# A change to a kernel

A Trainium2 kernel in Tile. Each change is traced through the code before it is run; then its result is given, and at the end why.

## The inputs

From the reference program:

~~~python
D_MODEL = 1024
BATCH = 1
SEQ = 128
DEPTH = 4
DEC_BATCH = 1
DEC_SEQ = 512
PAST_LEN = 128
GRID_W = 64
N_MIXERS = 4
N_FNET = (DEPTH + 3) // 4
N_ATTN = (DEPTH + 2) // 4
N_POOL = (DEPTH + 1) // 4
N_GMLP = DEPTH // 4
N_GROUPS = 4
GROUP_W = D_MODEL // N_GROUPS
HEAD_DIM = 128
N_Q_HEADS = D_MODEL // HEAD_DIM
N_KV_HEADS = 2
Q_PER_KV = N_Q_HEADS // N_KV_HEADS
Q_W = N_Q_HEADS * HEAD_DIM
KV_W = N_KV_HEADS * HEAD_DIM
QKV_W = Q_W + 2 * KV_W
Q_BLOCK = 128
ROPE_THETA = 10000.0
POOL_HALF = (1, 2, 4, 8)
CHUNK = 128
GMLP_W = 2 * D_MODEL
GMLP_GROUPS = 4
GMLP_GW = GMLP_W // GMLP_GROUPS
D_FF = ((8 * D_MODEL // 3 + 127) // 128) * 128
ALPHA = (2 * DEPTH) ** 0.25
BETA = (8 * DEPTH) ** -0.25
LN_EPS = 1e-6
kernel_name = "hybrid_diffusion_prefix_trunk_step"
F32 = jnp.float32
~~~

The reference program's inputs, by name, type and shape:

~~~text
x_prompt: float32 [1, 128, 1024]
x_sample: float32 [1, 512, 1024]
cache_k: float32 [1, 1, 128, 2, 128]
cache_v: float32 [1, 1, 128, 2, 128]
c: float32 [1, 1024]
c_ctx: float32 [1024]
w_mod: float32 [4, 1024, 6144]
b_mod: float32 [4, 6144]
ln_g: float32 [4, 2, 1024]
ln_b: float32 [4, 2, 1024]
ffn_w_up: float32 [4, 1024, 5632]
ffn_conv_w: float32 [4, 3, 2816]
ffn_conv_b: float32 [4, 2816]
ffn_w_down: float32 [4, 2816, 1024]
fnet_w_o: float32 [1, 1024, 1024]
attn_w_qkv: float32 [1, 1024, 1536]
attn_q_norm: float32 [1, 128]
attn_k_norm: float32 [1, 128]
attn_w_o: float32 [1, 1024, 1024]
pool_w: float32 [1, 4, 256, 256]
pool_scale: float32 [1, 1024]
gmlp_w_in: float32 [1, 1024, 4096]
gmlp_b_in: float32 [1, 4096]
gmlp_ln_g: float32 [1, 2048]
gmlp_ln_b: float32 [1, 2048]
gmlp_w_s: float32 [1, 4, 128, 128]
gmlp_b_s: float32 [1, 4, 128]
gmlp_w_o: float32 [1, 2048, 1024]
~~~

## The kernel

This version passes the check below. Parts that the changes do not touch are left out, as marked.

~~~python
import math
import types
from contextlib import ExitStack
import numpy as np
import concourse.bass as bass
import concourse.tile as tile
from concourse import mybir
F32 = mybir.dt.float32
F32R = mybir.dt.float32r
AF = mybir.ActivationFunctionType
ALU = mybir.AluOpType
AX = mybir.AxisListType
D = 1024
NK = 8
TS = 512
TP = 128
T = TS + TP
DEPTH = 4
DFF = 2816
NJ = DFF // 128
ALPHA = (2 * DEPTH) ** 0.25
EPS = 1e-6
EPS_POST = EPS / (ALPHA * ALPHA)
NQ = 8
NKV = 2
POOL_HALF = (1, 2, 4, 8)
NGRP = 4
GMW = 2 * D
HALVES = ((0, 256), (256, 640), (0, 384), (384, 640))
HW = 384
SEGS = (((0, 256, 0),), ((256, 512, 0), (512, 640, 1)), ((0, 384, 0),), ((384, 512, 0), (512, 640, 1)))
FFN_CHUNKS = ((0, 7), (7, 14), (14, 22))
SKEW = 7
HOLD = 0
KEEP = 4
PE_SUMS = False
MOD32 = (2, 0)
MODP = (1, 3)
HSKEW = 10
LAG = 2
VSKEW = 2
NORM_ACT = 0
BAND_RANGE = ((0, 136), (120, 264), (248, 392), (376, 512), (512, 640))
BAND_KIND = (0, 1, 1, 2, 3)
LNT = 7
BG = 1.0
LN_A = (1, 4, 3, 2, 1, 5, 4)
LN_B = (1, 9, 0, 0, 0, 0, 1, 9)
LN_P = (1, 1) + 20 * (2,)
V_LNG = 0
V_LNB = V_LNG + DEPTH * 2 * NK
V_BMOD = V_LNB + DEPTH * 2 * NK
V_CW = V_BMOD + DEPTH * 48
V_CB = V_CW + DEPTH * 3 * NJ
V_PS = V_CB + DEPTH * NJ
V_BU = V_PS + NK
V_QG = V_BU + 16
V_KG = V_QG + 1
V_C = V_KG + 1
V_CC = V_C + NK
V_GG = V_CC + NK
V_GB = V_GG + 16
V_N = V_GB + 16
def steps(g, n):
    for _ in range(n):
        next(g, None)
class Kern:
    def __init__(self, ctx, tc, a, upto=None, dbg=None):
        self.tc, self.nc, self.a = tc, tc.nc, a
        self.upto, self.dbg = upto, dbg
        self.n = 0
        P = lambda name, bufs, **kw: ctx.enter_context(tc.tile_pool(name=name, bufs=bufs, **kw))
        self.cp = P("cp", 1)
        self.actp = P("actp", 16)
        self.hlp = P("hlp", 6)
        self.rawp = P("rawp", 4)
        self.tmpp = P("tmpp", 5)
        self.smp = P("smp", 2)
        PS = bass.MemoryType.PSUM
        self.mmp = P("mmp", 4, space=PS)
        self.bcp = P("bcp", 3, space=PS)
        self.stp = P("stp", 1, space=PS)
    def nm(self, s):
        self.n += 1
        return f"{s}{self.n}"
    def act(self, shape=(128, 2, T), dt=F32R):
        return self.actp.tile(list(shape), dt, tag="act", name=self.nm("act"))
    def tmp(self, shape, dt=F32):
        return self.tmpp.tile(list(shape), dt, tag="tmp", name=self.nm("tmp"))
    def raw(self, shape):
        return self.rawp.tile(list(shape), F32, tag="raw", name=self.nm("raw"))
    def small(self, tag, shape, bufs=2):
        return self.smp.tile(list(shape), F32, tag=tag, name=self.nm(tag), bufs=bufs)
    def mm(self, shape=(128, 512)):
        return self.mmp.tile(list(shape), F32, tag="mm", name=self.nm("mm"))
    def bc(self, shape=(128, 512)):
        return self.bcp.tile(list(shape), F32, tag="bc", name=self.nm("bc"))
    def st(self, shape):
        return self.stp.tile(list(shape), F32, tag="st", name=self.nm("st"))
    def load(self, dst, src):
        self.nc.sync.dma_start(dst, src)
    def unit(self, src, shape, e=None):
        nc = self.nc
        r = self.raw(shape)
        self.load(r, src)
        hl = self.hlp.tile([128, 2] + list(shape[1:]), F32R, tag="hl", name=self.nm("hl"))
        nc.scalar.copy(hl[:, 0], r)
        (e or nc.vector).tensor_sub(hl[:, 1], r, hl[:, 0])
        return hl
    def split(self, dst, src):
        self.nc.scalar.copy(dst[:, 0], src)
        self.nc.vector.tensor_sub(dst[:, 1], src, dst[:, 0])
    def mm3(self, out, lhs, rhs, start, stop):
        t = self.nc.tensor
        t.matmul(out, lhs[0], rhs[0], start=start, stop=False)
        t.matmul(out, lhs[0], rhs[1], start=False, stop=False)
        t.matmul(out, lhs[1], rhs[0], start=False, stop=stop)
    def vec(self, col, n=1):
        return self.vecs[:, col:col + n]
    def consts(self):
        nc, a = self.nc, self.a
        cp = self.cp
        self.vecs = cp.tile([128, V_N], F32, name="vecs")
        self.load(self.vecs, a["vecs"])
        idt = self.raw([128, 128])
        self.load(idt, a["ident"])
        self.identr = cp.tile([128, 128], F32R, name="identr")
        nc.scalar.copy(self.identr, idt)
        self.ident = self.identr[:, :].bitcast(F32)
        self.onesD = cp.tile([128, 1], F32, name="onesD")
        nc.vector.memset(self.onesD, 1.0 / D)
        self.onesH = cp.tile([128, 1], F32, name="onesH")
        nc.vector.memset(self.onesH, 1.0 / 128)
        self.mhalf = cp.tile([128, 8], F32, name="mhalf")
        nc.vector.memset(self.mhalf, -0.5)
        self.x = cp.tile([128, NK, T], F32, name="x")
        self.cond = cp.tile([128, NK, 2], F32, name="cond")
        nc.scalar.activation(self.cond[:, :, 0], self.vec(V_C, NK), AF.Silu)
        nc.scalar.activation(self.cond[:, :, 1], self.vec(V_CC, NK), AF.Silu)
        self.condr = cp.tile([128, NK, 4], F32R, name="condr")
        nc.scalar.copy(self.condr[:, :, 0:2], self.cond)
        nc.vector.tensor_sub(self.condr[:, :, 2:4], self.cond, self.condr[:, :, 0:2])
        self.sel = cp.tile([4, 2], F32, name="sel")
        nc.vector.tensor_add(self.sel, self.ident[0:4, 0:2], self.ident[0:4, 2:4])
        self.cbc = cp.tile([128, 2, D], F32, name="cbc")
        self.aps = [cp.tile([128, T + 3], F32, name=f"ap{i}") for i in range(2)]
        self.bgq, self.bgf = [], 0.0
        self.mod = [cp.tile([128, 6, NK, 2], F32, name=f"mod{i}") for i in range(DEPTH)]
    def cond_rows(self):
        nc = self.nc
        for g in range(2):
            for i in range(2):
                ps = self.mm()
                for k in range(4):
                    nc.tensor.matmul(ps[:, 128 * k:128 * k + 128], self.cond[:, 4 * i + k, g:g + 1].to_broadcast([128, 128]),
                                     self.ident, start=True, stop=True)
                nc.scalar.copy(self.cbc[:, g, 512 * i:512 * i + 512], ps)
    def mod_post(self, L, ft, n, ps):
        nc = self.nc
        ch, kt = divmod(ft, NK)
        dst = self.mod[L][:, ch, kt:kt + n, :]
        nc.vector.tensor_tensor(out=dst, in0=ps, in1=self.vec(V_BMOD + 48 * L + ft, n).unsqueeze(2)
                                .to_broadcast([128, n, 2]), op=ALU.add)
        if ch in (1, 4):
            nc.vector.tensor_scalar(out=dst, in0=dst, scalar1=1.0, scalar2=None, op0=ALU.add)
        elif ch in (2, 5):
            nc.vector.tensor_scalar(out=dst, in0=dst, scalar1=1.0 / ALPHA, scalar2=None, op0=ALU.mult)
    def mod_mv(self, fb, pool=()):
        nc = self.nc
        ps = self.st([4, 512])
        for i in range(4):
            if fb in MOD32:
                u = self.raw_unit(self.a["wmod0"][fb, i], [128, 2, 512])
                for k in range(2):
                    nc.tensor.matmul(ps[0:2, :], self.cond[:, 2 * i + k, :], u[:, k], start=(i == 0 and k == 0),
                                     stop=(i == 3 and k == 1))
                if i < 3:
                    yield
                continue
            u = self.unit(self.a["wmod0"][fb, i], [128, 2, 512], nc.gpsimd if i in pool else None)
            for k in range(2):
                for p in range(2):
                    nc.tensor.matmul(ps, self.condr[:, 2 * i + k, :], u[:, p, k], start=(i == 0 and k == 0 and p == 0),
                                     stop=(i == 3 and k == 1 and p == 1))
            if i < 3:
                yield
        n = 2 if fb in MOD32 else 4
        sb = self.tmp([4, 512])
        nc.vector.tensor_copy(sb[0:n, :], ps[0:n, :])
        pt = self.bc([128, 4, 2])
        for i in range(4):
            nc.tensor.matmul(pt[:, i, :], sb[0:n, 128 * i:128 * i + 128], self.ident[0:2, 0:2] if n == 2 else self.sel,
                             start=True, stop=True)
        self.mod_post(0, 4 * fb, 4, pt)
        yield
    def mod_dve(self, L, f0, f1):
        nc = self.nc
        acc = self.small("macc", [128, 16, 2, 2], bufs=1)[:, 0:f1 - f0]
        for f in range(f0, f1):
            r = self.raw([128, D])
            self.load(r, self.a["wmod"][L - 1, f] if L else self.a["wmodg"][f - 40])
            for i in range(2):
                sl = slice(512 * i, 512 * i + 512)
                for g in range(2):
                    nc.vector.scalar_tensor_tensor(out=self.bc(), in0=r[:, sl], scalar=1.0, in1=self.cbc[:, g, sl],
                                                   op0=ALU.mult, op1=ALU.mult, accum_out=acc[:, f - f0, g, i:i + 1])
                yield
        nc.vector.tensor_add(acc[:, :, :, 0], acc[:, :, :, 0], acc[:, :, :, 1])
        for f in range(f0, f1, NK):
            self.mod_post(L, f, NK, acc[:, f - f0:f - f0 + NK, :, 0])
    def bg(self, n):
        self.bgf += n
        n = int(self.bgf)
        self.bgf -= n
        while n > 0 and self.bgq:
            try:
                next(self.bgq[0])
                n -= 1
            except StopIteration:
                self.bgq.pop(0)
    def bg_all(self):
        while self.bgq:
            self.bg(100)
    def m(self, L, ch, kt, g):
        return self.mod[L][:, ch, kt, g:g + 1]
    def sums_new(self, half, pe=False):
        w = HALVES[half][1] - HALVES[half][0]
        S = types.SimpleNamespace(first=None, last=None, pool=True, st=None, nt=w // 128, n=0)
        if pe:
            S.st = self.mm([128, 2, 3])
        elif w <= 256:
            t = self.tmp([128, 2, w])
            S.s = (t[:, 0], t[:, 1])
        else:
            S.s = (self.tmp([128, w]), self.tmp([128, w]))
        return S
    def sums_mm(self, S, q, x, n=None):
        for t in range(S.nt):
            self.nc.tensor.matmul(S.st[:, q, t:t + 1], x[:, 128 * t:128 * t + 128], self.onesD,
                                  start=n is None or n + q + t == 0, stop=n is None or (n, q, t) == (NK - 1, 1, S.nt - 1))
    def sums_add(self, S, z, t=None, scale=None, bias=None, pool=True):
        nc = self.nc
        src, kw = (z, {}) if t is None else (t, dict(scale=scale, bias=bias))
        n, S.n = S.n, S.n + 1
        if n == 0 and S.st is None:
            nc.scalar.activation(S.s[1], src, AF.Square, **kw)
            S.first, S.pool = z, pool
            return
        sq = self.small("lnt", [128, z.shape[1]], LNT)
        nc.scalar.activation(sq, src, AF.Square, **kw)
        if S.st is not None:
            self.sums_mm(S, 0, z, n)
            self.sums_mm(S, 1, sq, n)
            return
        nc.gpsimd.tensor_add(S.s[0], z, S.s[0] if n > 1 else S.first)
        self.sums_end(S)
        S.last = sq
    def sums_end(self, S):
        if S.last is not None:
            (self.nc.gpsimd if S.pool else self.nc.vector).tensor_add(S.s[1], S.s[1], S.last)
            S.last = None
    def ln_stats(self, S, half, eps):
        nc, v = self.nc, self.nc.vector
        a, b = HALVES[half]
        st = S.st
        if st is None:
            S.pool = False
            self.sums_end(S)
            S.st = st = self.st([128, 2, 3])
            for q in range(2):
                self.sums_mm(S, q, S.s[q])
        cv = self.small("lnv", [128, 2, 3])
        w = self.small("lnw", [128, 3])
        n = slice(0, S.nt)
        v.tensor_copy(cv[:, 0, n], st[:, 0, n])
        nc.scalar.activation(w[:, n], st[:, 0, n], AF.Square)
        v.tensor_sub(w[:, n], st[:, 1, n], w[:, n])
        v.tensor_scalar(out=w[:, n], in0=w[:, n], scalar1=0.0, scalar2=eps, op0=ALU.max, op1=ALU.add)
        nc.gpsimd.tensor_tensor(out=cv[:, 1, n], in0=w[:, n], in1=self.mhalf[:, n], op=ALU.pow)
        yield
        out = []
        for i in range(2):
            if b - a > 256:
                ps = self.bc()
            elif i == 0:
                both = self.bc()
                ps = both[:, 0:256]
            else:
                ps = both[:, 256:512]
            for t in range(S.nt):
                nc.tensor.matmul(ps[:, 128 * t:128 * t + 128], cv[:, i, t:t + 1].to_broadcast([128, 128]), self.ident,
                                 start=True, stop=True)
            out.append(ps[:, 0:b - a])
        yield out
    def ln1(self, MU, R, L, which, half, k, S=None):
        nc = self.nc
        a, b = HALVES[half]
        z = self.x[:, k, a:b]
        scale = self.vec(V_LNG + 16 * L + 8 * which + k)
        bias = self.vec(V_LNB + 16 * L + 8 * which + k)
        t = self.small("lnt", [128, b - a], LNT)
        nc.vector.tensor_sub(t, z, MU)
        nc.vector.tensor_mul(t, t, R)
        nc.scalar.activation(z, t, AF.Identity, scale=scale, bias=bias)
        if S is not None:
            self.sums_add(S, z, t, scale, bias, pool=False)
    def ln2(self, MU, R, L, ch, half, k, box):
        nc = self.nc
        a, b = HALVES[half]
        t = self.small("lnt", [128, b - a], LNT)
        nc.vector.tensor_sub(t, self.x[:, k, a:b], MU)
        nc.vector.tensor_mul(t, t, R)
        hf = box.get("hf")
        if hf is not None:
            dst = hf[k // 2][:, k % 2, a:b]
        elif half == 0:
            dst = box["h32"][:, k, :]
        else:
            dst = t
        for s0, s1, g in SEGS[half]:
            sl = slice(s0 - a, s1 - a)
            nc.scalar.activation(dst[:, sl], t[:, sl], AF.Identity, scale=self.m(L, ch + 1, k, g), bias=self.m(L, ch, k, g))
        if half == 1 and hf is None:
            h = box["h"][k]
            nc.scalar.copy(h[:, 0, a:b], t)
            (nc.gpsimd if k % 2 else nc.vector).tensor_sub(h[:, 1, a:b], t, h[:, 0, a:b])
    def late(self, box):
        a, b = HALVES[0]
        for k in range(NK):
            self.split(box["h"][k][:, :, a:b], box["h32"][:, k, :])
    def evac(self, ps, L, ch, m, half, gate=None):
        nc = self.nc
        a, _ = HALVES[half]
        for s0, s1, g in SEGS[half]:
            sc = self.m(L, ch, m, g) if gate is None else gate[:, m, g:g + 1]
            nc.vector.scalar_tensor_tensor(out=self.x[:, m, s0:s1], in0=ps[:, s0 - a:s1 - a], scalar=sc,
                                           in1=self.x[:, m, s0:s1], op0=ALU.mult, op1=ALU.add)
    def project(self, gs, units, L, ch, after, fill=None, halves=(0, 1)):
        ws = {}
        for half in halves:
            S = self.sums_new(half)
            first = half == halves[0]
            a, b = HALVES[half]
            for m in (range(NK) if first else range(NK - 1, -1, -1)):
                if first or m < NK - KEEP:
                    ws[m] = units(m)
                ps = self.mm([128, b - a])
                n = len(gs)
                for i in range(n):
                    self.mm3(ps, ws[m](i), (gs[i][:, 0, a:b], gs[i][:, 1, a:b]), i == 0, i == n - 1)
                if first and fill is not None:
                    fill()
                self.evac(ps, L, ch, m, half)
                self.sums_add(S, self.x[:, m, a:b])
                if not first:
                    i = NK - 1 - m
                    steps(ln, LN_A[i] if i < len(LN_A) else 0)
            if first:
                ln = after(half, S)
        steps(ln, 99)
        after(half, S)
    def new_h(self):
        return [self.act() for _ in range(NK)]
    def up_mm(self, hs, w, half):
        a, b = HALVES[half]
        ps = self.mm([128, b - a])
        for k in range(NK):
            self.mm3(ps, (w[:, 0, k], w[:, 1, k]), (hs[k][:, 0, a:b], hs[k][:, 1, a:b]), k == 0, k == NK - 1)
        return ps
    def up_mm32(self, h32, w):
        a, b = HALVES[0]
        ps = self.mm([128, b - a])
        for k in range(NK):
            self.nc.tensor.matmul(ps, w[:, k, :], h32[:, k, :], start=k == 0, stop=k == NK - 1)
        return ps
    def raw_unit(self, src, shape=(128, NK, 128)):
        r = self.raw(shape)
        self.load(r, src)
        return r
    def ffn_a(self, ap, ps, half):
        nc = self.nc
        if half == 0:
            nc.scalar.copy(ap[:, 1:257], ps)
        else:
            nc.scalar.copy(ap[:, 257:513], ps[:, 0:256])
            nc.scalar.copy(ap[:, 514:642], ps[:, 256:384])
    def ffn_g(self, L, j, ap, bA, bB):
        nc = self.nc
        cw = lambda i: self.vec(V_CW + (3 * L + i) * NJ + j)
        c = self.tmp([128, T])
        segs = ((slice(0, 512), 0), (slice(512, 640), 513))
        for sl, o in segs:
            n = sl.stop - sl.start
            nc.scalar.activation(c[:, sl], ap[:, o:o + n], AF.Identity, scale=cw(0), bias=self.vec(V_CB + L * NJ + j))
            for i in (1, 2):
                nc.vector.scalar_tensor_tensor(out=c[:, sl], in0=ap[:, o + i:o + i + n], scalar=cw(i), in1=c[:, sl],
                                               op0=ALU.mult, op1=ALU.add)
        nc.scalar.activation(c, c, AF.Gelu_apprx_tanh)
        g = self.tmp([128, T])
        nc.vector.tensor_mul(g[:, 0:256], c[:, 0:256], bA)
        nc.vector.tensor_mul(g[:, 256:640], c[:, 256:640], bB)
        o = self.act()
        self.split(o, g)
        return o
    def pads(self):
        for ap in self.aps:
            for c in (0, 513, 642):
                self.nc.gpsimd.memset(ap[:, c:c + 1], 0.0)
    def ffn_pre(self, L, box):
        nc, a = self.nc, self.a
        self.pads()
        box["held"], box["kept"] = [], {}
        for j in range(SKEW):
            t = self.act([128, 2, 256], F32)
            if j == SKEW - HOLD:
                self.late(box)
            for q in range(2):
                if j < SKEW - HOLD:
                    ps = self.up_mm32(box["h32"], self.raw_unit(a["wup"][L, 2 * j + q]))
                else:
                    w = box["kept"][j, q] = self.unit(a["wup"][L, 2 * j + q], [128, NK, 128])
                    ps = self.up_mm(box["h"], w, 0)
                nc.scalar.copy(t[:, q], ps)
                yield
            box["held"].append(t)
        if HOLD == 0:
            self.late(box)
    def ffn(self, L, box, side, after):
        nc, a = self.nc, self.a
        hs, held = box["h"], box["held"]
        gs = {}
        def wu(i):
            return self.unit(a["wup"][L, i], [128, NK, 128])
        def skew():
            for j in range(SKEW - 1, -1, -1):
                t = held[j]
                wa, wb = [box["kept"][j, q] if j >= SKEW - HOLD else wu(2 * j + q) for q in range(2)]
                ap = self.aps[j % 2]
                self.ffn_a(ap, t[:, 0], 0)
                self.ffn_a(ap, self.up_mm(hs, wa, 1), 1)
                self.bg(1)
                bB = self.up_mm(hs, wb, 1)
                self.bg(1)
                gs[j] = self.ffn_g(L, j, ap, t[:, 1], bB)
        def up(j):
            wa, wb = wu(2 * j), wu(2 * j + 1)
            ap = self.aps[j % 2]
            self.ffn_a(ap, self.up_mm(hs, wa, 0), 0)
            self.bg(BG)
            self.ffn_a(ap, self.up_mm(hs, wa, 1), 1)
            self.bg(BG)
            bA = self.up_mm(hs, wb, 0)
            self.bg(BG)
            bB = self.up_mm(hs, wb, 1)
            self.bg(BG)
            gs[j] = self.ffn_g(L, j, ap, bA, bB)
        def down_unit(k0, k1):
            def f(m):
                w = self.unit(a["wdn"][L, m, :, k0:k1, :], [128, k1 - k0, 128])
                return lambda i: (w[:, 0, i], w[:, 1, i])
            return f
        def down(k0, k1, last):
            us = down_unit(k0, k1)
            g = [gs[j] for j in range(k0, k1)]
            if last:
                self.project(g, us, L, 5, after, halves=(2, 3) if L in (1, 3) else (0, 1))
                return
            for m in range(NK):
                w = us(m)
                for half in range(2):
                    x0, x1 = HALVES[half]
                    ps = self.mm([128, x1 - x0])
                    for i in range(k1 - k0):
                        self.mm3(ps, w(i), (g[i][:, 0, x0:x1], g[i][:, 1, x0:x1]), i == 0, i == k1 - k0 - 1)
                    self.evac(ps, L, 5, m, half)
                    self.bg(BG)
        if L == 0:
            self.bgq.append(self.mod_dve(0, 40, 48))
        pend = None
        for ci, (k0, k1) in enumerate(FFN_CHUNKS):
            if ci == 0:
                skew()
            for j in range(max(k0, SKEW), k1):
                up(j)
                side(j)
                if pend is not None and j == k0:
                    down(*pend, False)
                    pend = None
            pend = (k0, k1)
        self.bg_all()
        down(*pend, True)
    def boundary(self, L, which, box, pre=None):
        def ln(half, S):
            st = self.ln_stats(S, half, EPS_POST)
            next(st)
            yield
            MU, R = next(st)
            yield
            if L == DEPTH - 1 and which == 1:
                a, b = HALVES[half]
                for k in range(NK):
                    self.ln1(MU, R, L, which, half, k)
                    self.load(self.a["y"][:, k, a:b], self.x[:, k, a:b])
                    yield
                return
            nL, ch = (L, 3) if which == 0 else (L + 1, 0)
            if half in (0, 2):
                if which == 1 and nL == 2:
                    box["hf"] = [self.act([128, 2, T], F32) for _ in range(NK // 2)]
                else:
                    box["h"] = self.new_h()
                    box["h32"] = self.hlp.tile([128, NK, 256], F32, tag="hl", name=self.nm("h32"))
            S = self.sums_new(half, PE_SUMS and (L, which) in ((1, 1), (2, 0)))
            for k in range(NK):
                self.ln1(MU, R, L, which, half, k, S)
                yield
            st = self.ln_stats(S, half, EPS)
            next(st)
            yield
            MU, R = next(st)
            yield
            for k in range(NK):
                self.ln2(MU, R, nL, ch, half, k, box)
                yield
        def after(half, S):
            g = ln(half, S)
            if half in (0, 2):
                return g
            for i, _ in enumerate(pre(box) if pre is not None else ()):
                sched = LN_P if half == 3 else LN_B
                steps(g, sched[i] if i < len(sched) else 0)
            steps(g, 99)
        return after
    def fnet(self, after):
        nc, a = self.nc, self.a
        def mods(*fbs):
            for fb in fbs:
                yield from self.mod_mv(fb, MODP)
        xn = [[self.act([128, 5, 256]) for _ in range(2)] for _ in range(NGRP)]
        xts = [self.act([128, D], F32) for _ in range(5)]
        m20 = mods(2, 0)
        for t in range(5):
            self.load(xts[t], a["xtok"][:, t, :])
            steps(m20, 1)
        for t in range(5):
            xt = xts[t]
            bs = self.small("bs", [128, 2, 6])
            nc.vector.bn_stats(bs[:, 0, :], xt[:, 0:512])
            nc.vector.bn_stats(bs[:, 1, :], xt[:, 512:1024])
            mv = self.small("mv", [128, 2])
            nc.vector.bn_aggr(mv, bs)
            r = self.small("r0", [128, 2])
            nc.vector.tensor_scalar(out=r[:, 0:1], in0=mv[:, 1:2], scalar1=EPS, scalar2=None, op0=ALU.add)
            nc.gpsimd.tensor_tensor(out=r[:, 1:2], in0=r[:, 0:1], in1=self.mhalf[:, 0:1], op=ALU.pow)
            nc.vector.tensor_scalar(out=xt, in0=xt, scalar1=mv[:, 0:1], scalar2=r[:, 1:2],
                                    op0=ALU.subtract, op1=ALU.mult)
            for g in range(NGRP):
                sl = slice(256 * g, 256 * g + 256)
                nc.scalar.copy(xn[g][0][:, t, :], xt[:, sl])
                (nc.gpsimd if g % 2 else nc.vector).tensor_sub(xn[g][1][:, t, :], xt[:, sl], xn[g][0][:, t, :])
        F = [self.unit(a["dft_t"][:, 2 * i:2 * i + 2, :], [128, 2, 512]) for i in range(2)]
        Fp = self.unit(a["dft_p"], [128, 128])
        o, A = [], {}
        def seq(g):
            A[g] = []
            for kt in range(2):
                k = 2 * g + kt
                sl = slice(128 * kt, 128 * kt + 128)
                ps = self.mm()
                for t in range(4):
                    self.mm3(ps, (xn[g][0][:, t, sl], xn[g][1][:, t, sl]),
                             (F[t // 2][:, 0, t % 2], F[t // 2][:, 1, t % 2]), t == 0, t == 3)
                pp = self.bc([128, 128])
                self.mm3(pp, (xn[g][0][:, 4, sl], xn[g][1][:, 4, sl]), (Fp[:, 0], Fp[:, 1]), True, True)
                at = self.tmp([128, T])
                sc = [self.m(0, 1, k, i) for i in range(2)]
                nc.scalar.activation(at[:, 0:257], ps[:, 0:257], AF.Identity, scale=sc[0])
                nc.scalar.activation(at[:, 257:322], pp[:, 0:65], AF.Identity, scale=sc[1])
                nc.scalar.activation(at[:, 322:577], ps[:, 257:512], AF.Identity, scale=sc[0])
                nc.scalar.activation(at[:, 577:640], pp[:, 65:128], AF.Identity, scale=sc[1])
                for c, gr, n in ((0, 0, TS), (257, 1, TP)):
                    nc.vector.scalar_tensor_tensor(out=at[:, c:c + 1], in0=self.m(0, 0, k, gr), scalar=math.sqrt(n),
                                                   in1=at[:, c:c + 1], op0=ALU.mult, op1=ALU.add)
                hl = self.act()
                self.split(hl, at)
                A[g].append(hl)
        def feat(g):
            Ag = A.pop(g)
            for lt in range(2):
                ls = slice(128 * lt, 128 * lt + 128)
                out = self.tmp([128, T])
                P, Q = self.mm(), self.mm()
                for kt in range(2):
                    self.mm3(P[:, 0:322], (CS[:, 0, 0, kt, ls], CS[:, 1, 0, kt, ls]),
                             (Ag[kt][:, 0, 0:322], Ag[kt][:, 1, 0:322]), kt == 0, kt == 1)
                for kt in range(2):
                    self.mm3(Q[:, 0:318], (CS[:, 0, 1, kt, ls], CS[:, 1, 1, kt, ls]),
                             (Ag[kt][:, 0, 322:640], Ag[kt][:, 1, 322:640]), kt == 0, kt == 1)
                qs = self.small("lnt", [128, 318], LNT)
                nc.scalar.copy(qs, Q[:, 0:318])
                for base, n, p0, q0 in ((0, TS, 0, 0), (512, TP, 257, 255)):
                    h = n // 2
                    p1, q = P[:, p0 + 1:p0 + h], qs[:, q0:q0 + h - 1]
                    nc.vector.tensor_copy(out[:, base:base + h + 1:h], P[:, p0:p0 + h + 1:h])
                    nc.vector.tensor_sub(out[:, base + 1:base + h], p1, q)
                    nc.vector.tensor_add(out[:, base + h + 1:base + n][:, ::-1], p1, q)
                hl = self.act()
                self.split(hl, out)
                o.append(hl)
        steps(m20, 8)
        seq(0)
        m31 = mods(3, 1)
        steps(m31, 3)
        seq(1)
        steps(m31, 5)
        CS = self.unit(a["dft_c"], [128, 2, 2, 256])
        feat(0)
        m45 = mods(4, 5)
        seq(2)
        steps(m45, 2)
        feat(1)
        steps(m45, 2)
        seq(3)
        nc.vector.tensor_copy(self.x[:, 0, 0:2], A[2][0][:, 0, 0:2].bitcast(F32))
        self.load(self.x, a["xT"])
        steps(m45, 2)
        feat(2)
        steps(m45, 2)
        feat(3)
        self.cond_rows()
        m69 = mods(8, 6, 9, 7)
        def us(m):
            w = self.unit(a["wfo"][m], [128, NK, 128])
            return lambda i: (w[:, 0, i], w[:, 1, i])
        self.project(o, us, 0, 2, after, lambda: steps(m69, 2))
    def attention_pre(self, box):
        nc, a = self.nc, self.a
        kq = [self.act([128, 2, T], F32) for _ in range((NKV + NQ) // 2)]
        msq = self.smp.tile([128, NKV + NQ, 5], F32, tag="msq", name="msq", bufs=1)
        inv = self.smp.tile([128, NKV + NQ, 5], F32, tag="rq", name="rq", bufs=1)
# ... lines 641 to 643 left out
        def flush():
            while pend:
                i, x0, x1, sq = pend.pop(0)
                n = (x1 - x0) // 128
                st = self.mm([128, 3])
                for t in range(n):
                    nc.tensor.matmul(st[:, t:t + 1], sq[:, 128 * t:128 * t + 128], self.onesH, start=True, stop=True)
                nc.vector.tensor_scalar(out=msq[:, i, x0 // 128:x1 // 128], in0=st[:, 0:n], scalar1=EPS, scalar2=None,
                                        op0=ALU.add)
        def head(i, half, ps):
            x0, x1 = HALVES[half]
            flush()
            sq = self.tmp([128, HW])[:, 0:x1 - x0]
            nc.scalar.activation(sq, ps, AF.Square)
            nc.scalar.activation(dst(i)[:, x0:x1], ps, AF.Identity, scale=self.vec(V_KG if i < NKV else V_QG))
            pend.append((i, x0, x1, sq))
        V = self.hlp.tile([128, 2, 4, 256], F32R, tag="hl", name="V")
        kp, vp = self.aps[0][:, 0:256].rearrange("p (a b) -> p a b", a=2), self.aps[0][:, 256:512]
        def vals(t, ps):
            if t < 4:
                self.split(V[:, :, t, :], ps)
            else:
                nc.scalar.copy(vp, ps)
                self.load(a["new_v"], vp)
        for i in range(HSKEW):
            head(i, 0, self.up_mm32(box["h32"], self.raw_unit(wi(i))))
            yield
        wv = [self.raw_unit(a["wv"][:, 4 * i:4 * i + 4, :], [128, 4, 256]) for i in range(2)]
        for t in range(2):
# ... lines 673 to 677 left out
            flush()
            yield
        box["heads"] = inv, msq, wi, dst, head, flush, V, kp, vp, vals
    def attention(self, box, after):
# ... lines 682 to 690 left out
        Vc = self.rawp.tile([128, 2, 256], F32R, tag="raw", name="Vc")
        self.split(Vc, cr[:, 1])
        K = []
        def rope(x):
            t = self.tmp([128, TS])
            for p in (0, 32, 64, 96):
                q = p ^ 32
                self.load(t[p:p + 32, :], x[q:q + 32, 0:TS])
            nc.vector.tensor_mul(t, t, sin)
            nc.gpsimd.tensor_mul(x[:, 0:TS], x[:, 0:TS], cos)
            nc.vector.tensor_add(x[:, 0:TS], x[:, 0:TS], t)
        def finish(i):
            nc.gpsimd.tensor_tensor(out=inv[:, i, :], in0=msq[:, i, :], in1=self.mhalf[:, 0:5], op=ALU.pow)
            x = dst(i)
            if i < NKV:
                R = [self.mm(), self.mm([128, 128])]
# ... lines 707 to 716 left out
            if i < NKV:
                hl = self.act()
                self.split(hl[:, :, 0:TS], x[:, 0:TS])
                self.split(hl[:, :, TS:T], cr[:, 0, 128 * i:128 * i + 128])
                K.append(hl)
        self.late(box)
        for i in range(NKV + NQ):
# ... lines 724 to 740 left out
        def softmax(parts, c, p):
            n = len(parts)
            mx = self.small("mx", [128, 4], 4)
            sm = self.small("sm", [128, 4], 4)
            for i, s in enumerate(parts):
                nc.vector.reduce_max(mx[:, i:i + 1], s, axis=AX.X)
# ... lines 747 to 796 left out
        def values(h, t):
            ks = slice(128 * (h // (NQ // NKV)), 128 * (h // (NQ // NKV)) + 128)
            if t == 4:
                p = pts.pop((h, 2))
                po = self.st([128, 128])
                nc.tensor.matmul(po, vp[:, ks], p[:, 128:256], start=True, stop=True)
                self.split(o[h][:, :, TS:T], po)
            elif t % 2 == 1:
                pt = pts.pop((h, t // 2))
                po = self.st([128, 256])
                for kt in range(5):
                    v = (V[:, 0, kt, ks], V[:, 1, kt, ks]) if kt < 4 else (Vc[:, 0, ks], Vc[:, 1, ks])
                    self.mm3(po, v, (pt[0][:, kt, :], pt[1][:, kt, :]), kt == 0, kt == 4)
                self.split(o[h][:, :, 256 * (t // 2):256 * (t // 2) + 256], po)
        def q_split(h):
            oh = self.act()
            self.split(oh[:, :, 0:TS], dst(NKV + h)[:, 0:TS])
            o.append(oh)
        q_split(0)
        items = [(h, t) for h in range(NQ) for t in range(5)]
# ... lines 817 to 825 left out
        def us(m):
            w = self.unit(a["wao"][m], [128, NK, 128])
            return lambda i: (w[:, 0, i], w[:, 1, i])
        self.project(o, us, 1, 2, after)
    def pool_pre(self, box):
# ... lines 831 to 833 left out
        gate = self.smp.tile([128, NK, 2], F32, tag="pgate", name="pgate", bufs=1)
# ... lines 835 to 839 left out
        for i in range(2):
            self.load(band[i], a["band"][i])
        def hw(ts):
            for i in range(2):
                for t in ts:
                    ps = self.mm()
                    for gi in range(2):
                        for kt in range(2):
                            nc.tensor.matmul(ps[:, 256 * gi:256 * gi + 256], box["hf"][2 * i + gi][:, kt, 128 * t:128 * t + 128],
                                             w[i][:, gi, kt, :], start=(gi == 0 and kt == 0), stop=(gi == 1 and kt == 1))
                    nc.scalar.copy(u[t][:, 512 * i:512 * i + 512], ps)
        def mix(half):
            x0, x1 = HALVES[half]
            S = self.sums_new(half, PE_SUMS)
            for m in range(NK):
                ps = self.mm([128, x1 - x0])
                nc.tensor.matmul(ps, zero[:, 0:128], zero[:, 0:x1 - x0], start=True, stop=False)
                for t in range(5):
                    lo, hi = BAND_RANGE[t]
# ... lines 859 to 862 left out
                    nc.tensor.matmul(ps[:, c0 - x0:c1 - x0], u[t][:, 128 * m:128 * m + 128],
                                     band[m // 4][:, (m // 2) % 2, BAND_KIND[t], c0 - off:c1 - off], start=False,
                                     stop=(t == 4 or BAND_RANGE[t + 1][0] >= x1))
                self.evac(ps, 2, 2, m, half, gate)
                self.sums_add(S, self.x[:, m, x0:x1], pool=False)
            return S
        box["pool"] = hw, mix
        hw((0, 1, 2))
        yield
        ln = self.after[2, 0](0, mix(0))
        yield
        for _ in ln:
            yield
    def pool(self, box, after):
        hw, mix = box["pool"]
        hw((3, 4))
        after(1, mix(1))
    def gmlp_pre(self, box):
# ... lines 881 to 884 left out
        def vt(f, t):
            return v0[f][:, t, :] if f < 2 else v[f // 2][:, t, 128 * (f % 2):128 * (f % 2) + 128]
        stats = self.tmp([128, 5, 9, 6])
        def v_post(fb, t, ps, bias):
            z = self.tmp([128, 512])
            nc.vector.tensor_add(z, ps, bias)
            for f, i, n in (((0, 0, 1), (1, 1, 1), (2, 2, 2)) if fb == 0 else ((4 * fb, 0, 2), (4 * fb + 2, 2, 2))):
                d = vt(f, t) if n == 1 else v[f // 2][:, t, :]
                nc.scalar.activation(d, z[:, 128 * i:128 * i + 128 * n], AF.Gelu_apprx_tanh)
                nc.vector.bn_stats(stats[:, t, (f + 2) // 2 if f > 1 else f, :], d)
        def v_bias(fb):
            bias = self.tmp([128, 512])
            self.load(bias, a["gbc"][:, fb])
            return bias
        for fb in range(VSKEW):
            ps = [self.mm(), self.mm()]
            for i in range(4):
                w = self.raw_unit(a["wgv"][fb, i], [128, 2, 512])
                for k in (2 * i, 2 * i + 1):
                    for t in range(2):
                        nc.tensor.matmul(ps[t], h32[:, k, 128 * t:128 * t + 128], w[:, k % 2], start=k == 0, stop=k == NK - 1)
                yield
            bias = v_bias(fb)
            for t in range(2):
                v_post(fb, t, ps[t], bias)
        box["v"] = vt, v, stats, v_post, v_bias
    def gmlp(self, box, after):
# ... lines 912 to 925 left out
        mv = self.smp.tile([128, 5, 2], F32, tag="vmv", name="vmv", bufs=1)
        rv = self.smp.tile([128, 5], F32, tag="vrv", name="vrv", bufs=1)
        for t in range(5):
            nc.vector.bn_aggr(mv[:, t, :], stats[:, t])
        nc.vector.tensor_scalar(out=rv, in0=mv[:, :, 1], scalar1=EPS, scalar2=None, op0=ALU.add)
        rv2 = self.smp.tile([128, 5], F32, tag="vrv2", name="vrv2", bufs=1)
        nc.gpsimd.tensor_tensor(out=rv2, in0=rv, in1=self.mhalf[:, 0:5], op=ALU.pow)
# ... lines 933 to 936 left out
        nm = self.smp.tile([128, 5], F32, tag="vnm", name="vnm", bufs=1)
# ... lines 938 to 945 left out
        def chain(k0, k1, last):
            g = gs[k0:k1]
            def us2():
                box = {}
                def us(m):
                    if k1 - k0 == 8:
                        w = self.unit(a["wgo"][m // 2, :, m % 2, k0:k1, :], [128, 8, 128])
                        return lambda i: (w[:, 0, i], w[:, 1, i])
                    if m % 2 == 0 or m // 2 not in box:
                        box[m // 2] = self.unit(a["wgo"][m // 2, :, :, k0:k1, :], [128, 2, k1 - k0, 128])
                    w = box[m // 2]
                    return lambda i: (w[:, 0, m % 2, i], w[:, 1, m % 2, i])
                return us
# ... lines 959 to 962 left out
            for m in range(NK):
                w = us(m)
                for half in range(2):
                    x0, x1 = HALVES[half]
                    ps = self.mm([128, x1 - x0])
                    for i in range(k1 - k0):
                        self.mm3(ps, w(i), (g[i][:, 0, x0:x1], g[i][:, 1, x0:x1]), i == 0, i == k1 - k0 - 1)
                    self.evac(ps, 3, 2, m, half)
        early = [self.hlp.tile([128, 2, T], F32R, tag="hl", name=self.nm("g")) for _ in range(3)]
# ... lines 972 to 974 left out
        for f in range(16):
# ... lines 976 to 985 left out
            for half in range(2):
                x0, x1 = HALVES[half]
                ps = self.up_mm(hs, wu, half)
                nc.scalar.activation(u[:, x0:x1], ps, AF.Gelu_apprx_tanh, bias=self.vec(V_BU + f))
            s1, s2 = self.mm([128, 4, 128]), self.mm([128, 1, 128])
            for t in range(5):
                dst = s1[:, t, :] if t < 4 else s2[:, 0, :]
                nc.tensor.matmul(dst, xf[:, t, :], wsT[:, gr, :], start=True, stop=True)
            c = self.small("lnt", [128, 1, 128], LNT)
            nc.vector.scalar_tensor_tensor(out=c, in0=wsum[:, gr:gr + 1, :], scalar=self.vec(V_GB + f), in1=bsb[:, gr:gr + 1, :],
                                           op0=ALU.mult, op1=ALU.add)
# ... lines 997 to 1003 left out
            self.split(hl, gf)
            gs.append(hl)
            if f + 1 in bounds:
                chain(*bounds[f + 1], f == 15)
    def dump(self):
        for k in range(NK):
            self.load(self.a["y"][:, k, :], self.x[:, k, :])
# ... lines 1011 to 1015 left out
        self.after = {k: self.boundary(*k, boxes[k], pre.get(k)) for k in boxes}
        for L in range(DEPTH):
# ... lines 1018 to 1023 left out
            def side(j, nxt=L + 1, L=L):
                if j == 7 and nxt < DEPTH:
                    self.bgq += [self.mod_dve(nxt, 16 * i, 16 * i + 16) for i in range(3)]
# ... lines 1027 to 1029 left out
def _c(a):
    return np.ascontiguousarray(a)
def _fm(a):
    a = a.reshape(a.shape[:-1] + (a.shape[-1] // 128, 128))
    return np.moveaxis(a, -1, 0)
# ... lines 1035 to 1037 left out
    def dft_seq(n):
        k = np.arange(n)
        ang = 2 * np.pi * (np.outer(k, k) % n) / n
        c, s = np.cos(ang) / np.sqrt(n), np.sin(ang) / np.sqrt(n)
        return np.concatenate([c[:, :n // 2 + 1], s[:, 1:n // 2]], 1)
# ... lines 1043 to 1085 left out
    def wtiles(w):
        kk, mm = w.shape
        return w.reshape(kk // 128, 128, mm // 128, 128).transpose(2, 1, 0, 3)
# ... lines 1089 to 1108 left out
_OUTS = {"y": (128, NK, T), "new_k": (2, 128, 128), "new_v": (128, 256)}
def kernel(**inputs):
    import concourse.bacc as _bacc
    from concourse.bass_utils import run_bass_kernel_spmd as _run
    ins = _layout({k: np.asarray(v) for k, v in inputs.items()})
    nc = _bacc.Bacc("TRN2", target_bir_lowering=False, num_devices=1)
    aps, arrays = {}, {}
    for n, v in ins.items():
        arrays[f"in_{n}"] = v
        aps[n] = nc.dram_tensor(f"in_{n}", v.shape, F32, kind="ExternalInput").ap()
    for n, s in _OUTS.items():
        aps[n] = nc.dram_tensor(f"out_{n}", s, F32, kind="ExternalOutput").ap()
# ... lines 1121 to 1128 left out
~~~

## The check

Each version is built for the chip and then run in the instruction-level simulator with its race detector on. The run must end, and the outputs must be finite and agree with the reference within bounds. A version can fail by a data race, a semaphore race, a deadlock, NaN or inf, wrong values, a read of memory that it has not written, or a refusal by the build. The simulator fills memory that was never written with NaN and refuses most reads of bytes that still belong to an earlier tile. Tile gives a tile its slot at its first write; tiles of one tag take their slots in the order in which the code first writes them, while other ready work may be reordered; a deadlock over slots is found when the kernel is built.

## Change 1, to the kernel above

~~~diff
--- before.py
+++ after.py
@@ -43,6 +43,8 @@
 BAND_RANGE = ((0, 136), (120, 264), (248, 392), (376, 512), (512, 640))
 BAND_KIND = (0, 1, 1, 2, 3)
 LNT = 7
+AHEAD = 1
+TOGETHER = False
 BG = 1.0
 LN_A = (1, 4, 3, 2, 1, 5, 4)
 LN_B = (1, 9, 0, 0, 0, 0, 1, 9)
@@ -280,7 +282,7 @@
         yield
         out = []
         for i in range(2):
-            if b - a > 256:
+            if b - a > 256 or not TOGETHER:
                 ps = self.bc()
             elif i == 0:
                 both = self.bc()
@@ -292,23 +294,29 @@
                                  start=True, stop=True)
             out.append(ps[:, 0:b - a])
         yield out
-    def ln1(self, MU, R, L, which, half, k, S=None):
+    def centre(self, MU, half):
+        a, b = HALVES[half]
+        ts = []
+        for k in range(NK + AHEAD):
+            if k < NK:
+                t = self.small("lnt", [128, b - a], LNT)
+                self.nc.vector.tensor_sub(t, self.x[:, k, a:b], MU)
+                ts.append(t)
+            if k >= AHEAD:
+                yield k - AHEAD, ts[k - AHEAD]
+    def ln1(self, t, R, L, which, half, k, S=None):
         nc = self.nc
         a, b = HALVES[half]
         z = self.x[:, k, a:b]
         scale = self.vec(V_LNG + 16 * L + 8 * which + k)
         bias = self.vec(V_LNB + 16 * L + 8 * which + k)
-        t = self.small("lnt", [128, b - a], LNT)
-        nc.vector.tensor_sub(t, z, MU)
         nc.vector.tensor_mul(t, t, R)
         nc.scalar.activation(z, t, AF.Identity, scale=scale, bias=bias)
         if S is not None:
             self.sums_add(S, z, t, scale, bias, pool=False)
-    def ln2(self, MU, R, L, ch, half, k, box):
+    def ln2(self, t, R, L, ch, half, k, box):
         nc = self.nc
         a, b = HALVES[half]
-        t = self.small("lnt", [128, b - a], LNT)
-        nc.vector.tensor_sub(t, self.x[:, k, a:b], MU)
         nc.vector.tensor_mul(t, t, R)
         hf = box.get("hf")
         if hf is not None:
@@ -498,8 +506,8 @@
             yield
             if L == DEPTH - 1 and which == 1:
                 a, b = HALVES[half]
-                for k in range(NK):
-                    self.ln1(MU, R, L, which, half, k)
+                for k, t in self.centre(MU, half):
+                    self.ln1(t, R, L, which, half, k)
                     self.load(self.a["y"][:, k, a:b], self.x[:, k, a:b])
                     yield
                 return
@@ -511,16 +519,16 @@
                     box["h"] = self.new_h()
                     box["h32"] = self.hlp.tile([128, NK, 256], F32, tag="hl", name=self.nm("h32"))
             S = self.sums_new(half, PE_SUMS and (L, which) in ((1, 1), (2, 0)))
-            for k in range(NK):
-                self.ln1(MU, R, L, which, half, k, S)
+            for k, t in self.centre(MU, half):
+                self.ln1(t, R, L, which, half, k, S)
                 yield
             st = self.ln_stats(S, half, EPS)
             next(st)
             yield
             MU, R = next(st)
             yield
-            for k in range(NK):
-                self.ln2(MU, R, nL, ch, half, k, box)
+            for k, t in self.centre(MU, half):
+                self.ln2(t, R, nL, ch, half, k, box)
                 yield
         def after(half, S):
             g = ln(half, S)
~~~

### Trace

**Step 1. The diff by hunk.**
- Constants: `AHEAD = 1`, `TOGETHER = False` are added.
- `ln_stats`: the branch for narrow halves now calls `self.bc()` for each of MU and R. It touches PSUM tag "bc", three slots.
- `centre`: a new generator that issues `tensor_sub(t, self.x[:, k, a:b], MU)` one k ahead. It touches tag "lnt", seven slots.
- `ln1`, `ln2`: take `t` instead of MU; their own allocation and subtraction are gone.
- `boundary`: the three k loops iterate over `centre`.

**Step 2. Does `centre` yield the right tiles?** With NK = 8 and AHEAD = 1 the loop runs k = 0..8.
- k = 0: t0 is subtracted, nothing is yielded.
- k = 1: t1 is subtracted, (0, t0) is yielded.
- k = 7: t7 is subtracted, (6, t6) is yielded.
- k = 8: no subtraction, (7, t7) is yielded.

There are eight yields, the same count as `range(NK)`, so each `yield` in `ln` keeps its place. `MU` is bound in `ln` before each call.

**Step 3. Does the early subtraction read the wrong x?** In `ln1` trip k, the write is `nc.scalar.activation(z, t, AF.Identity, ...)` to `x[:, k, a:b]`. The early subtraction reads `x[:, k+1, a:b]`, a different k. The second `centre` call starts after all eight `ln1` trips. Values agree, closed by `z = self.x[:, k, a:b]`.

**Step 4. Operand legality.** The subtraction has x in SBUF and MU in PSUM; the multiplication has t in SBUF and R in PSUM. Each has one PSUM tensor input, which the Trainium skill's PSUM page allows VectorE. With `ps = self.bc()` of [128, 512] and two 128-column matmuls for a 256-wide half, `ps[:, 0:b - a]` is exactly what was written. Four bytes times 512 is one 2 KiB bank.

**Step 5. Total PSUM.** `mmp` 4, `bcp` 3 and `stp` 1 make eight banks, all of them, unchanged. So "bc" remains at three slots while its demand rises for 256-wide halves: from one slot to two per layer norm. The question is whether two layer norms are ever open together with at least one of them narrow.

**Step 6. A lone pair within one `ln`.** Post-norm MU and R are read through k = 7, then the second MU and R are written. The second MU takes the third slot and the second R waits for the first MU, whose last reader is earlier in code. That closes, since every release precedes the demand.

**Step 7. Two `ln` generators at once.** `pool_pre` calls `ln = self.after[2, 0](0, mix(0))` and then runs `for _ in ln: yield`. The driver is in `after`:
`sched = LN_P if half == 3 else LN_B` and `steps(g, sched[i] ...)`. For L = 1 the last down projection uses `halves=(2, 3)`, so g is `boundary(1, 1)` on half 3, columns 384 to 640, width 256. The new `ln` (call it q) is on half 0, width 256. The map `pre` is left out, but `box["hf"]` is made only for `which == 1 and nL == 2`, and `pool_pre` reads `box["hf"]`. Lines 831 to 833 and 835 to 839 are left out too; the printed yields number two, and q has 1+1+8+1+1+8 = 20, which matches `LN_P = (1, 1) + 20 * (2,)` exactly.

Previously g needed one bank and q one. Now each needs two: four in three slots.

**Step 8. The interleaving by hand.**
- i = 0: `hw((0, 1, 2))`; g steps once, to its statistics.
- i = 1: `mix(0)`; g steps once, and g.MU and g.R are written: two bc slots.
- i = 2: q steps to its statistics; g steps twice. Trip 0 writes lnt t0, t1; trip 1 writes t2 and sq1 (trip 0 squares into `S.s[1]`, no lnt).
- i = 3: q writes q.MU in the third bc slot, and q.R needs a fourth. g then does trips 2 and 3: t3, sq2, t4, sq3.
- i = 4: q trip 0: q.t0, q.t1, and `tensor_mul(t, t, R)` on q.t0. g trips 4 and 5: t5, sq4, t6, sq5.
- i = 5: q trip 1: q.t2, then q.sq1. g trips 6 and 7: t7, sq6, then sq7.

At q.R, the open readers are:
- g.MU: subtractions for t4 to t7, as well as t3, still to come in code.
- g.R: multiplications from trip 2 on.
- q.MU: all of q's subtractions.

None of the three slots is free by code already issued.

**Step 9. Can reordering rescue it?** Ready work may move ahead of the stalled q.R matmuls, so later subtractions of g could run first and release g.MU. t3, t4, t5 and t6 read only g.MU and x, and q.t0, q.t1 read q.MU, so none of them is blocked by q.R directly. The last reader of g.MU is the subtraction into t7. That tile follows q.sq1 in the order of first writes under tag "lnt".

q.sq1 is written by `nc.scalar.activation(sq, src, AF.Square, **kw)` with src = q.t1 after `nc.vector.tensor_mul(t, t, R)`, which reads q.R. So t7 cannot take its slot before q.sq1 is written.

The cycle is: q.R waits for a bc slot; g.MU would free one only after t7's subtraction; t7 comes behind q.sq1; q.sq1 needs q.R.

**Step 10. Is another bc slot released sooner?** g.R is needed by `tensor_mul` on t7, which is later than the subtraction into t7. q.MU is needed by q.t2 to q.t7, and q.t3 comes after q.sq1 in the lnt order as well. Neither helps. Background tiles do not change this: `self.bg_all()` runs before the last `down`, and no `mod_mv` is open at L = 1.

**Step 11. Remaining places: lnt alone.** One `ln` holds t_k, t_{k+1}, sq_{k-1} and sq_k, four. In `project`, a second sum adds its last square and the new one, giving six of seven. That step fits. With two `ln` streams, the pressure is higher, but the bc cycle is already closed without it.

The other narrow half under `project` is half 0 beside half 1's accumulation, which uses "mm", "tmp" and "lnt" but no bc; the `mod_mv` fill runs only in the first half, before `ln` exists.

**Step 12. Weighing.** Data order, shapes and operands hold. The fault is over PSUM slots: splitting MU and R makes the overlap of `boundary(1, 1)` half 3 with `boundary(2, 0)` half 0 need four bc tiles from three, and the lnt order stops the scheduler working around it. The unseen lines could only alter this by adding a yield, which the length of `LN_P` argues against. The forecast is a deadlock found when the kernel is built.

Verdict before the run: it deadlocks (chance of passing: 7 in 100).

### Result

The version deadlocked.

~~~text
DeadlockException: Deadlock detected!
Tile raw2509_15303 (needed by I-15304, InstDMACopy from kernel.py::103) is waiting for a slot of tag 'raw' of pool 'rawp' (bufs=4); all of that tag's slots are held by raw2351_14659, raw2352_14661, raw2482_15193, raw2487_15220.
Tile bc2397_14839 (needed by I-14840, InstMatmult from kernel.py::293) is waiting for a slot of tag 'bc' of pool 'bcp' (bufs=3); all of that tag's slots are held by bc2386_14802, bc2387_14805, bc2396_14836.
If the tiles on a line above must be live at the same time, raise bufs= for their tag or give some of them another tag.
  line 1129, in kernel: with tile.TileContext(nc) as tc, ExitStack() as ctx:
~~~

## Trying a fix

Steps 7 to 10 found it: bc2386 and bc2387 are g.MU and g.R, bc2396 is q.MU, and bc2397 is q.R, refused a fourth slot at its matmul (line 293). The raw2509 line is likely downstream. Only q needs sharing, so boundary (2, 0) gets it.

~~~diff
--- before.py
+++ after.py
@@ -45,5 +45,5 @@
 LNT = 7
 AHEAD = 1
-TOGETHER = False
+TOGETHER = ((2, 0),)
 BG = 1.0
 LN_A = (1, 4, 3, 2, 1, 5, 4)
@@ -262,5 +262,5 @@
             (self.nc.gpsimd if S.pool else self.nc.vector).tensor_add(S.s[1], S.s[1], S.last)
             S.last = None
-    def ln_stats(self, S, half, eps):
+    def ln_stats(self, S, half, eps, key=None):
         nc, v = self.nc, self.nc.vector
         a, b = HALVES[half]
@@ -283,5 +283,5 @@
         out = []
         for i in range(2):
-            if b - a > 256 or not TOGETHER:
+            if b - a > 256 or key not in TOGETHER:
                 ps = self.bc()
             elif i == 0:
@@ -500,5 +500,5 @@
     def boundary(self, L, which, box, pre=None):
         def ln(half, S):
-            st = self.ln_stats(S, half, EPS_POST)
+            st = self.ln_stats(S, half, EPS_POST, (L, which))
             next(st)
             yield
@@ -523,5 +523,5 @@
                 self.ln1(t, R, L, which, half, k, S)
                 yield
-            st = self.ln_stats(S, half, EPS)
+            st = self.ln_stats(S, half, EPS, (L, which))
             next(st)
             yield
~~~

g keeps two banks and q shares one: three of three. g's second pair comes after its first pair's last readers in code, and q's second after g ends. The hidden risk is "lnt" under two streams: one stream peaks at four tiles while the other keeps two between trips, six of seven. Other narrow norms stay split and do not meet another norm. Left-out uses of "bc" or "lnt" remain the chief doubt. Chance of passing: 88 in 100.

The patched version passed the check.

The run confirms that with q's pair in one tile the version builds and passes; it was not run on a chip. The patch cures the fault. It gives up the split for boundary (2, 0) on half 0. "Only q needs sharing" is too narrow: by the count, sharing g's pair instead would also make three. That `raw` was downstream was a guess; the patch lowers only the demand for `bc`, and no wait on `raw` came back. The tag `bc` is still full while g and q overlap, with no slot to spare.

## Why change 1 failed

The deciding rule is the code's `bufs=3` for `bcp`, together with Tile's rule that tiles of one tag are first written in code order. The second rule makes the likely closing link: the last subtraction that reads g's MU goes into a tile queued behind q's sq1. Before the change, the width test alone put MU and R of each narrow half into the shared `both` tile, so g and q held two slots in all.

On a chip. The build stops while the instructions are being ordered, so no program exists and nothing reaches a chip.

The trace in hindsight. Steps 7 to 9 decided it and hold: four `bc` tiles in three slots, and t7 behind q's sq1 in the "lnt" order. Step 8's interleaving up to q's MU is borne out by the eight names between bc2387 and bc2396: q's st, lnv and lnw, then g's tmp, t0, t1, t2 and sq1. Step 7 rested on the left-out `pre` map and on unseen lines of `pool_pre`; the tile numbers support that pairing. The trace did not foresee the `raw` wait, which did not come back in the patched version. That the "lnt" order holds up t7 is not named in the message and stays likely. Step 11's room in "lnt" agrees with the pass of the patched version, which keeps `AHEAD = 1` and seven slots. Its six tiles under `project` are one too many: while `ln` holds its four, the sum in `project` keeps only its last square, so the peak in code order is five.

To carry over. When a shared tile is split in two, count the tag's live tiles over all generators that are stepped alternately, not within one generator. Then check whether anything, such as the first-write order in another tag, keeps the last reader of a held tile behind the waiting one.
